# A change to a kernel

A Trainium2 kernel in raw Bass for eight cores. Each change is traced through the code before it is run; then its result is given, and at the end why.

## The reference

~~~python
import jax, jax.numpy as jnp
from jax import lax
D_MODEL = 1024
BATCH = 2
SEQ = 16384
DEPTH = 4
N_MIXERS = 2
N_A = (DEPTH + 1) // 2
N_B = DEPTH // 2
CONV_WIDTH = 31
CONV_INNER = D_MODEL
POOL_INNER = D_MODEL
POOL_WINDOWS = (2, 4, 8, 16)
POOL_GROUPS = len(POOL_WINDOWS)
POOL_GC = POOL_INNER // POOL_GROUPS
RMS_EPS = 1e-6
LN_EPS = 1e-5
def rmsnorm(x, g):
    xf = x.astype(jnp.float32)
    y = xf * lax.rsqrt(jnp.mean(xf * xf, axis=-1, keepdims=True) + RMS_EPS)
    return (y * g.astype(jnp.float32)).astype(x.dtype)
def layernorm(x, g, b):
    xf = x.astype(jnp.float32)
    mu = jnp.mean(xf, axis=-1, keepdims=True)
    var = jnp.mean(jnp.square(xf - mu), axis=-1, keepdims=True)
    y = (xf - mu) * lax.rsqrt(var + LN_EPS)
    return (y * g.astype(jnp.float32) + b.astype(jnp.float32)).astype(x.dtype)
def conformer_conv_branch(h, w_in, dw, dw_b, ln_g, ln_b, w_out):
    p = jnp.einsum('bsd,de->bse', h, w_in)
    a, b, z = jnp.split(p, 3, axis=-1)
    u = a * jax.nn.sigmoid(b)
    u = lax.conv_general_dilated(
        u, dw[:, None, :].astype(u.dtype), window_strides=(1,),
        padding=[(CONV_WIDTH - 1, 0)],
        dimension_numbers=('NWC', 'WIO', 'NWC'),
        feature_group_count=CONV_INNER) + dw_b
    u = layernorm(u, ln_g, ln_b)
    u = jax.nn.silu(u) * jax.nn.silu(z)
    return jnp.einsum('bse,ed->bsd', u, w_out)
def multiscale_pool_branch(h, w_in, w_grp, b_grp, scale, w_out):
    p = jnp.einsum('bsd,de->bse', h, w_in)
    u, z = jnp.split(p, 2, axis=-1)
    S = u.shape[1]
    uf = u.astype(jnp.float32)
    cs = jnp.pad(jnp.cumsum(uf, axis=1), ((0, 0), (1, 0), (0, 0)))
    pos = jnp.arange(S, dtype=jnp.int32) + 1
    outs = []
    for g, w in enumerate(POOL_WINDOWS):
        sl = slice(g * POOL_GC, (g + 1) * POOL_GC)
        csg = cs[:, :, sl]
        upper = csg[:, 1:]
        lower = jnp.pad(csg[:, :S + 1 - w], ((0, 0), (w - 1, 0), (0, 0)))
        count = jnp.minimum(pos, w).astype(jnp.float32)[None, :, None]
        d = (upper - lower) / count - uf[:, :, sl]
        outs.append(jnp.einsum('bsc,cd->bsd', d.astype(u.dtype), w_grp[g]))
    y = (jnp.concatenate(outs, axis=-1) + b_grp) * scale
    y = y * jax.nn.silu(z)
    return jnp.einsum('bse,ed->bsd', y, w_out)
def setup_inputs(seed: int = 0) -> dict:
    key = jax.random.key(seed)
    ks = jax.random.split(key, 16)
    D, EA, EB = D_MODEL, CONV_INNER, POOL_INNER
    nrm = jax.random.normal
    f32 = jnp.float32
    return {
        "x": nrm(ks[0], (BATCH, SEQ, D), f32),
        "norm_g": 1.0 + 0.05 * nrm(ks[1], (DEPTH, D), f32),
        "final_g": 1.0 + 0.05 * nrm(ks[2], (D,), f32),
        "conv_w_in": nrm(ks[3], (N_A, D, 3 * EA), f32) * D ** -0.5,
        "conv_dw": nrm(ks[4], (N_A, CONV_WIDTH, EA), f32) * CONV_WIDTH ** -0.5,
        "conv_dw_b": 0.02 * nrm(ks[5], (N_A, EA), f32),
        "conv_ln_g": 1.0 + 0.05 * nrm(ks[6], (N_A, EA), f32),
        "conv_ln_b": 0.02 * nrm(ks[7], (N_A, EA), f32),
        "conv_w_out": nrm(ks[8], (N_A, EA, D), f32) * EA ** -0.5,
        "pool_w_in": nrm(ks[9], (N_B, D, 2 * EB), f32) * D ** -0.5,
        "pool_w_grp": nrm(ks[10], (N_B, POOL_GROUPS, POOL_GC, POOL_GC), f32) * POOL_GC ** -0.5,
        "pool_b_grp": 0.02 * nrm(ks[11], (N_B, EB), f32),
        "pool_scale": 1.0 + 0.1 * nrm(ks[12], (N_B, EB), f32),
        "pool_w_out": nrm(ks[13], (N_B, EB, D), f32) * EB ** -0.5,
    }
def reference(x, norm_g, final_g, conv_w_in, conv_dw, conv_dw_b, conv_ln_g,
              conv_ln_b, conv_w_out, pool_w_in, pool_w_grp, pool_b_grp,
              pool_scale, pool_w_out):
    h = x
    for i in range(DEPTH):
        hn = rmsnorm(h, norm_g[i])
        j = i // N_MIXERS
        if i % N_MIXERS == 0:
            y = conformer_conv_branch(hn, conv_w_in[j], conv_dw[j], conv_dw_b[j],
                                      conv_ln_g[j], conv_ln_b[j], conv_w_out[j])
        else:
            y = multiscale_pool_branch(hn, pool_w_in[j], pool_w_grp[j], pool_b_grp[j],
                                       pool_scale[j], pool_w_out[j])
        h = h + y
    return rmsnorm(h, final_g)
~~~

## The kernel

This version passes the check below. Parts that the changes do not touch are left out, as marked.

~~~python
import numpy as np
import concourse.bass as bass
import concourse.mybir as mybir
from concourse.bass_utils import run_bass_kernel_spmd
from contextlib import ExitStack
F32 = mybir.dt.float32
BF16 = mybir.dt.bfloat16
ALU = mybir.AluOpType
AF = mybir.ActivationFunctionType
NCORES = 8
D = 1024
NQ = 8
SEQ = 16384
TOK_PER_CORE = 4096
HALO = 128
# ... lines 16 to 18 left out
NT = 3
P = 8
S = 176
TT = P * S
S0 = (0, 64, 128)
LEN = (64, 64, 48)
N = (512, 512, 384)
XOFF = (0, 4096, 8192)
# ... lines 27 to 29 left out
HC = 4
US = S + HC
NLAY = 4
NG = NLAY * NT
# ... lines 34 to 50 left out
def layer(g):
    return g // NLAY, g % NLAY, (g % NLAY) // 2
def is_conv(g):
    return (g % NLAY) % 2 == 0
def conv_no(g):
    return 2 * (g // NLAY) + (g % NLAY) // 2
RING = []
PLACE = {}
EVICT = {}
# ... lines 60 to 116 left out
SKIP_AB = {0: 32, 2: 80}
SKIP_ZO = {0: 64, 1: 80, 2: 112, 3: 128}
def lo(g, c):
    return SKIP_AB.get(g, 0) if c == 0 else 0
def zo(g, c):
    return SKIP_ZO.get(g, 0) if c == 0 else 0
def wab(g, c):
    return N[c] - lo(g, c)
def wzo(g, c):
    return N[c] - zo(g, c)
def zs(g):
    return SKIP_ZO.get(g, 0) // P
def lo_rms(t, L, c):
    if L == 4:
        return HALO if t == 0 and c == 0 else 0
    return lo(4 * t + L, c)
RMS = []
for _t in range(NT):
    if _t == 0:
        RMS += [(0, 0, c) for c in range(3)]
    RMS += [(_t, L, c) for L in range(1, 4) for c in range(3)]
    if _t + 1 < NT:
        RMS += [(_t + 1, 0, c) for c in range(3)]
# ... lines 140 to 145 stand in the diff
    nc = bass.Bass("TRN2", target_bir_lowering=False, dynamic_dma_scratch_size=8192)
    x_d = nc.dram_tensor("x", [128, NT, 8 * TT], F32, kind="ExternalInput").ap()
    w_d = nc.dram_tensor("w", [NW, 128, 1024], F32, kind="ExternalInput").ap()
# ... lines 149 to 152 left out
    out_d = nc.dram_tensor("out", [128, NT, 8 * TT], F32, kind="ExternalOutput").ap()
    vd = nc.dram_tensor("vd", [8, 8, 128, S], BF16, kind="Internal").ap()
    lnd = nc.dram_tensor("lnd", [2 * TT], F32, kind="Internal").ap()
    wps = nc.dram_tensor("wps", [2, 8, 128, 2, 512], BF16, kind="Internal").ap()
    with ExitStack() as es:
# ... lines 158 to 161 left out
        x_sb = [sb(f"x{c}", [128, NQ, N[c]], F32) for c in range(3)]
        slot = [sb(f"slot{i}", [128, NQ, 512], BF16) for i in range(4)]
        vreg = sb("vreg", [128, 8 * TT], BF16)
        creg = sb("creg", [128, 32 * US + 24 * S], BF16)
# ... lines 166 to 170 left out
        rbreg = sb("rb", [128, 2 * TT + 2 * S], F32)
        band = [sb(f"band{i}", [128, 8 * NJ * 8], F32) for i in range(3)]
        hist = [sb(f"hist{j}", [128, NQ, P, HC], BF16) for j in range(2)]
        prevT = [sb(f"prevT{j}", [128, D], BF16) for j in range(2)]
        prm = sb("prm_sb", [128, NPRM], F32)
        PM = sb("PM", [128, 13, 128], BF16)
# ... lines 177 to 180 left out
        ps = [es.enter_context(nc.psum_tensor(f"ps{i}", [128, 512], F32)) for i in range(8)]
        v_ch = vreg[:].rearrange("r (q p s) -> r q p s", q=NQ, p=P)
        uT = vreg[:].rearrange("r (b c) -> r b c", b=NB)
        def part(reg, a, n, k):
            return reg[:, a:a + n * k].rearrange("r (k n) -> r k n", k=k)
        u_sb = [part(creg, i * 8 * US, US, P) for i in range(2)]
        uph = [part(creg, (2 + i) * 8 * US, US, 8) for i in range(2)]
# ... lines 188 to 193 stand in the diff
        s2 = sq[:, 1, 0:2 * S].bitcast(F32)
        xp = [creg[:, 0:8192].bitcast(F32).rearrange("r (k n) -> r k n", k=NQ),
              cwreg[:, 0:8192].bitcast(F32).rearrange("r (k n) -> r k n", k=NQ),
              part(rbreg, 0, 384, NQ)]
        stage = slot[3][:].rearrange("r k n -> r (k n)").rearrange("r (i h c) -> r i h c", i=4, h=2)
        m_rms, m_p, m_conv, m_stat, m_pool = map(sem, ("m_rms", "m_p", "m_conv", "m_stat", "m_pool"))
        a_sq, a_lg, a_r, a_tanh, a_sz, a_uT, a_vsq, a_mu2, a_lnl, a_lnr, a_y, a_hi, a_ho = map(
            sem, ("a_sq", "a_lg", "a_r", "a_tanh", "a_sz", "a_uT", "a_vsq", "a_mu2", "a_lnl", "a_lnr", "a_y", "a_hi", "a_ho"))
        v_bs, v_hn, v_fin, v_u, v_ph, v_fold, v_var, v_nmr, v_n1, v_n2, v_gate, v_pg, v_add, v_x = map(
            sem, ("v_bs", "v_hn", "v_fin", "v_u", "v_ph", "v_fold", "v_var", "v_nmr", "v_n1", "v_n2", "v_gate", "v_pg",
# ... lines 204 to 209 left out
        d_x = [[sem(f"d_x{c}_{i}") for i in range(2)] for c in range(3)]
        d_o = [sem(f"d_o{c}") for c in range(3)]
        d_uph = [sem(f"d_uph{i}") for i in range(2)]
        d_vw = [sem(f"d_vw{i}") for i in range(2)]
        d_v = [sem(f"d_v{i}") for i in range(8)]
        d_xp = [sem(f"d_xp{c}") for c in range(3)]
        d_band = [sem(f"d_band{i}") for i in range(3)]
        d_prev = [sem(f"d_prev{j}") for j in range(2)]
# ... lines 218 to 221 left out
        def hn(g, c):
            return slot[(2 * g + c) % 4][:, :, 0:N[c]]
        def sz(g, c):
            return slot[(2 * g + c + 3) % 4][:, :, 0:N[c]]
        def ph(ap):
            return ap.rearrange("r (p s) -> r p s", p=P)
        def phases(ap):
            return ap.rearrange("r (s p) -> r p s", p=P)
        def intime(ap):
            return ap.rearrange("r (p s) -> r s p", p=P)
        def half(n):
            return tmp[n // 2 % 2][:, n % 2, :]
        def vv(g, e, c):
            return v_ch[:, e, :, S0[c] + zo(g, c) // P:S0[c] + LEN[c]]
        def vv2(g, e, c):
            return v_ch[:, e:e + 2, :, S0[c] + zo(g, c) // P:S0[c] + LEN[c]]
        def row2(g, i, c):
            r = rb[c][:, i, :].rearrange("r (p s) -> r p s", p=P)[:, :, zo(g, c) // P:]
# ... lines 240 to 245 stand in the diff
                if n >= 4:
                    kind, count = RING[n - 4]
# ... lines 248 to 254 left out
            def rms(t, L, c):
                n = rms_no(t, L, c)
                if n:
                    q.wait_ge(a_lg, n)
                if L % 2 == 1 and c == 0:
                    q.wait_ge(v_nmr, conv_no(4 * t + L - 1) + 1)
                q.wait_ge(a_sq, 8 * n + 8)
                a = lo_rms(t, L, c)
                for k in range(NQ):
                    mm = q.matmul(out=ps[7][:, a:N[c]], lhsT=ones[:], rhs=sq[:, k, a:N[c]],
                                  start=(k == 0), stop=(k == NQ - 1))
                mm.then_inc(m_rms, 1)
            def proj_ab(g, e, c):
                for part in range(2):
# ... lines 269 to 271 left out
                    for k in range(NQ):
                        if e == 0 and part == 0:
                            q.wait_ge(v_hn, hn_no(g, c) + k + 1)
                        mm = q.matmul(out=o[:, 0:wab(g, c)], lhsT=wr[:, w, k * 128:k * 128 + 128],
                                      rhs=hn(g, c)[:, k, lo(g, c):], start=(k == 0), stop=(k == NQ - 1))
                    mm.then_inc(m_p, 1)
            def conv(g, e):
# ... lines 279 to 282 left out
                q.wait_ge(d_uph[w], 128 * (4 * n + e // 2 + 1))
                a = zs(g)
                for h in range(4):
# ... lines 286 to 288 left out
                    if m >= 3:
                        q.wait_ge(v_ph, m - 2)
                    for gr in (2 * h, 2 * h + 1):
                        for i in range(NJ):
                            mm = q.matmul(out=ps[4 + m % 3][:, (gr % 2) * S + a:(gr % 2) * S + S],
# ... lines 294 to 296 left out
                    mm.then_inc(m_conv, 1)
            def stat(g, e):
# ... lines 299 to 306 left out
                for gr in range(8):
# ... lines 308 to 310 left out
                    mm = q.matmul(out=ps[7][:, S + a:2 * S], lhsT=PM[:, 12, :], rhs=sqph[:, gr, a:], start=False,
                                  stop=end, skip_group_check=True)
                mm.then_inc(m_stat, 1)
            def fold(j, k, h):
# ... lines 315 to 318 left out
                for gi in (2 * h, 2 * h + 1):
                    for kk in range(2):
                        mm = q.matmul(out=o[:, (gi % 2) * 256:(gi % 2) * 256 + 256],
# ... lines 322 to 325 left out
                mm.then_inc(m_p, 1)
            def proj_z(g, c, e):
# ... lines 328 to 330 left out
                for k in range(NQ):
                    mm = q.matmul(out=o[:, 0:wzo(g, c)], lhsT=wr[:, w, k * 128:k * 128 + 128],
                                  rhs=hn(g, c)[:, k, zo(g, c):], start=(k == 0), stop=(k == NQ - 1))
                mm.then_inc(m_p, 1)
            def proj_u(g, h, b):
# ... lines 336 to 340 left out
                for k in range(NQ):
                    if h == 0 and i == 0:
                        q.wait_ge(v_hn, hn_no(g, c) + k + 1)
                    w = wslot(g, "U", 4 * h + k // 2)
                    mm = q.matmul(out=o[:, :], lhsT=hn(g, c)[:, k, 128 * i:128 * i + 128],
                                  rhs=wr[:, w, (k % 2) * 512:(k % 2) * 512 + 512], start=(k == 0), stop=(k == NQ - 1))
                mm.then_inc(m_p, 1)
            def pool(g, c, e):
                t, L, j = layer(g)
                n = conv_no(g - 1)
                m = 24 * n + 8 * c + e
                if c == 0 and e == 0:
                    q.wait_ge(d_pm, 16)
                    q.wait_ge(v_ph, 32 * (n + 1))
                    q.wait_ge(a_uT, 22 * (n + 1))
                    if t:
                        q.wait_ge(d_prev[j], 16 * t)
# ... lines 358 to 360 left out
                for i in range(z // 128, LEN[c] // 16):
                    b = BLK.index((c, i))
# ... lines 363 to 375 stand in the diff
                    weights(g, "O", e)
                o, w = free_bank("o", g, c, e), wslot(g, "O", e)
                n = conv_no(g) if is_conv(g) else conv_no(g - 1)
                for k in range(NQ):
                    if e == 0:
                        if is_conv(g):
# ... lines 382 to 384 left out
                    rhs = vv(g, k, c) if is_conv(g) else sz(g, c)[:, k, 0:wzo(g, c)]
                    mm = q.matmul(out=o[:, 0:wzo(g, c)], lhsT=wr[:, w, k * 128:k * 128 + 128], rhs=rhs,
                                  start=(k == 0), stop=(k == NQ - 1))
                mm.then_inc(m_p, 1)
            q.wait_ge(g_const, 1)
            for g in range(NG):
                t, L, j = layer(g)
                if is_conv(g):
                    if g == 0:
                        rms(0, 0, 0)
# ... lines 395 to 403 stand in the diff
                    for e in range(2, NQ):
                        for c in range(3):
# ... lines 406 to 423 left out
                else:
                    for h in range(2):
                        for b in range(NB):
                            proj_u(g, h, b)
                            if h == 0 and b == 1:
                                rms(t, L, 2)
                    for c in range(3):
                        for e in range(NQ):
                            proj_z(g, c, e)
                            pool(g, c, e)
                            if L == 3 and t + 1 < NT:
                                if (c, e) == (1, 0):
                                    rms(t + 1, 0, 0)
                                if (c, e) == (2, 2):
                                    rms(t + 1, 0, 1)
# ... lines 439 to 447 stand in the diff
            def square_x(t, L, c, e):
                n, a = rms_no(t, L, c), lo_rms(t, L, c)
                if e == 0 and n:
                    q.wait_ge(m_rms, n)
                xk = x_sb[c]
                if L:
                    q.wait_ge(v_x, 24 * (4 * t + L - 1) + 8 * c + e + 1)
                elif t:
                    xk = xp[c]
                    q.wait_ge(d_xp[c], 16 * t)
                elif e % 4 == 0:
                    q.wait_ge(d_x[c][e // 4], 16)
                q.activation(out=sq[:, e, a:N[c]], in_=xk[:, e, a:], func=AF.Square).then_inc(a_sq, 1)
            def root(t, L, c):
                n, a = rms_no(t, L, c), lo_rms(t, L, c)
                q.wait_ge(m_rms, n + 1)
                if n >= 2:
                    tt, ll, cc = RMS[n - 2]
                    if ll < 4:
                        q.wait_ge(v_hn, hn_no(4 * tt + ll, cc) + 8)
                    else:
                        q.wait_ge(v_fin, 24 * tt + 8 * cc + 8)
                r = rr[n % 2][:, a:N[c]]
                q.activation(out=r, in_=ps[7][:, a:N[c]], func=AF.Ln, bias=epsr[:, 0:1], scale=1.0).then_inc(a_lg, 1)
                q.wait_ge(a_lg, n + 1)
                q.activation(out=r, in_=r, func=AF.Exp, bias=zero1[:, 0:1], scale=-0.5).then_inc(a_r, 1)
            def tanh_b(g, e, c):
                n, m = EVICT[("b", g, e, c)], wab(g, c)
                q.wait_ge(m_p, PLACE[("b", g, e, c)] + 1)
                if n > 4:
                    q.wait_ge(v_u, n - 4)
# ... lines 479 to 495 stand in the diff
                        q.wait_ge(d_st[i], 32 * (g // 2 + 1))
                q.wait_ge(m_p, PLACE[("z", g, c, e)] + 1)
                m = wzo(g, c)
                o, z = sz(g, c)[:, e, 0:m], bank("z", g, c, e)[:, 0:m]
                if is_conv(g):
                    o, z = ph(o), phases(z)
                q.activation(out=o, in_=z, func=AF.Silu).then_inc(a_sz, 1)
            def square_v(g, e):
                n = 8 * conv_no(g) + e
                q.wait_ge(v_ph, 4 * n + 4)
# ... lines 506 to 511 stand in the diff
                q.activation(out=s1[:, a:], in_=ps[7][:, a:S], func=AF.Square).then_inc(a_mu2, 1)
                q.wait_ge(v_var, n + 1)
# ... lines 514 to 519 left out
            def silu_v(g, c, e):
                j = layer(g)[2]
                m = 12 * conv_no(g) + 4 * c + e // 2
                q.wait_ge(v_n2, m + 1)
                q.activation(out=vv(g, e, c), in_=ph(tmp[m % 2][:, e % 2, 0:wzo(g, c)]), func=AF.Silu,
                             bias=pcol(P_LNB + j * 8 + e), scale=pcol(P_LNG + j * 8 + e)).then_inc(a_y, 1)
            def copy_u(g, h, b):
                q.wait_ge(m_p, PLACE[("u", g, h, b)] + 1)
                q.activation(out=uT[:, b, h * 512:h * 512 + 512], in_=bank("u", g, h, b)[:, :],
                             func=AF.Copy).then_inc(a_uT, 1)
            q.wait_ge(g_const, 1)
            q.wait_ge(d_prm, 16)
            for g in range(NG):
                t, L, j = layer(g)
                ahead = L == 3 and t + 1 < NT
                if g == 0:
                    for e in range(NQ):
                        square_x(0, 0, 0, e)
                    root(0, 0, 0)
                    for e in range(NQ):
                        square_x(0, 0, 1, e)
# ... lines 541 to 555 stand in the diff
                    for e in range(2, NQ):
                        if e == 2:
                            history_out(g, 0)
                        for c in range(3):
                            if c == 1:
                                history_out(g, e - 1)
# ... lines 562 to 568 stand in the diff
                        for e in range(NQ):
# ... lines 570 to 579 stand in the diff
                    for e in range(0, NQ, 2):
                        square_x(t, L + 1, 0, e)
                        square_x(t, L + 1, 0, e + 1)
# ... lines 583 to 586 left out
                else:
                    for h in range(2):
                        for b in range(NB):
                            copy_u(g, h, b)
                            if h == 0 and b == 1:
                                root(t, L, 2)
                    for c in range(3):
                        for e in range(NQ):
                            silu_z(g, c, e)
                            if ahead:
                                i = 8 * c + e
                                if i < 8:
                                    square_x(t + 1, 0, 0, i)
                                if i == 9:
                                    root(t + 1, 0, 0)
                                if 10 <= i < 18:
                                    square_x(t + 1, 0, 1, i - 10)
# ... lines 604 to 613 left out
                for c in range(1, 3):
# ... lines 615 to 618 left out
                    if c == 2 and ahead:
                        root(t, L + 1, 1)
            root(NT - 1, 4, 2)
        def vector_program(q):
            def norm(g, c, ks=range(NQ)):
                t, L, _ = layer(g)
                n, a = rms_no(t, L, c), lo(g, c)
                for k in ks:
                    if k == 0:
                        q.wait_ge(a_r, n + 1)
                    xk = xp[c] if L == 0 and t else x_sb[c]
                    q.scalar_tensor_tensor(out=hn(g, c)[:, k, a:], in0=xk[:, k, a:], scalar=pcol(P_GAIN + L * 8 + k),
                                           in1=rr[n % 2][:, a:N[c]], op0=ALU.mult, op1=ALU.mult).then_inc(v_hn, 1)
            def final(t, c, ks=range(NQ)):
                n, a = rms_no(t, 4, c), lo_rms(t, 4, c)
                for k in ks:
                    if k == 0:
                        q.wait_ge(a_r, n + 1)
                    xk = x_sb[c][:, k, a:]
                    q.scalar_tensor_tensor(out=xk, in0=xk, scalar=pcol(P_GAIN + 32 + k), in1=rr[n % 2][:, a:N[c]],
                                           op0=ALU.mult, op1=ALU.mult).then_inc(v_fin, 1)
            def next_norm(t, L, c, ks):
                if L == 3:
                    final(t, c, ks)
# ... lines 643 to 655 stand in the diff
            def evict_v(g, e):
                j, n, w, a = layer(g)[2], conv_no(g), e % 2, zs(g)
                if 8 * n + e >= 2:
                    q.wait_ge(m_stat, 8 * n + e - 1)
                    q.wait_ge(d_vw[w], 16 * (4 * n + e // 2))
                for h in range(4):
# ... lines 662 to 664 left out
                    q.tensor_tensor(out=vph[w][:, 2 * h:2 * h + 2, a:],
                                    in0=ps[4 + m % 3][:, 0:2 * S].rearrange("r (g s) -> r g s", g=2)[:, :, a:],
                                    in1=prm[:, c0:c0 + 2].unsqueeze(2).to_broadcast([128, 2, S - a]),
                                    op=ALU.add).then_inc(v_ph, 1)
# ... lines 669 to 676 left out
            def ln_var(g):
                n, a = conv_no(g), zs(g)
# ... lines 679 to 684 left out
            def shift(g, c, e):
                m = 12 * conv_no(g) + 4 * c + e // 2
                if e == 0:
                    q.wait_ge(d_ln[c], 16 * (conv_no(g) + 1))
                if c == 0:
                    q.wait_ge(d_v[e], 16 * (conv_no(g) + 1))
                    q.wait_ge(d_v[e + 1], 16 * (conv_no(g) + 1))
# ... lines 692 to 696 left out
                q.tensor_tensor(out=t4, in0=t4, in1=row2(g, 1, c), op=ALU.add).then_inc(v_n2, 1)
            def gate(g, c, e):
                m = 12 * conv_no(g) + 4 * c + e // 2
                q.wait_ge(a_y, 2 * m + 2)
                q.wait_ge(a_sz, EVICT[("z", g, c, e + 1)])
# ... lines 702 to 704 left out
            def pool_gate(g, c, e):
                j, m = layer(g)[2], 24 * conv_no(g - 1) + 8 * c + e
                q.wait_ge(m_pool, m + 1)
                q.wait_ge(a_sz, EVICT[("z", g, c, e)])
# ... lines 709 to 712 left out
            def add(g, c, e):
                z = zo(g, c)
                q.wait_ge(m_p, PLACE[("o", g, c, e)] + 1)
                if g % NLAY == 0 and g and e % 4 == 0:
                    q.wait_ge(d_x[c][e // 4], 16 * (g // NLAY + 1))
                o = bank("o", g, c, e)[:, 0:wzo(g, c)]
                xe = x_sb[c][:, e, z:]
                if is_conv(g):
                    xt = xe.rearrange("r (s p) -> r s p", p=P)
# ... lines 722 to 724 left out
                if z and z < HALO:
                    ins.then_inc(v_add, 1)
                    q.wait_ge(v_add, 8 * g + e + 1)
                    xh = x_sb[0][:, e, z:HALO]
# ... lines 729 to 735 left out
            for g in range(NG):
                t, L, j = layer(g)
                if is_conv(g):
                    if g == 0:
# ... lines 740 to 750 stand in the diff
                                final(t - 1, 1, range(4 * c, 4 * c + 4))
                            elif L == 0 and g and (c, e) in ((1, 1), (2, 0)):
                                final(t - 1, 2, range(4 * c - 4, 4 * c))
                            elif L and c == 0 and e == 1:
                                norm(g, 2, range(0, 4))
                            elif L and c == 1 and e == 0:
                                norm(g, 2, range(4, 8))
# ... lines 758 to 798 left out
        def gpsimd_program(q):
            def load(*key):
                n = PIECE[key]
                (src, i), place = PIECES[n][0], None
                if n >= NS:
                    q.wait_ge(m_p, PIECES[n - NS][1] + 1)
                if src == "w":
                    piece = w_d[i]
                else:
                    j, i = i
                    if key[0] < NLAY:
                        for k in range(4):
                            q.wait_ge(d_st[k], 32 * (j + 1))
                    piece = wps[j, i].rearrange("r k c -> r (k c)")
                q.dma_start(out=wr[:, n % NS, :], in_=piece).then_inc(d_w[n % NS], 16)
            def build(n, e):
                for h in range(2):
                    if 8 * n + e >= 2:
                        q.wait_ge(m_conv, 4 * (8 * n + e - 2) + 2 * h + 2)
                    if h == 0:
                        q.wait_ge(d_band[(8 * n + e) % 3], 16 * ((8 * n + e) // 3 + 1))
                    half_band = band[(8 * n + e) % 3][:, h * 4 * NJ * 8:(h + 1) * 4 * NJ * 8]
                    q.tensor_tensor(out=cw[2 * (e % 2) + h].rearrange("r g (c i) -> r g c i", i=P),
                                    in0=half_band.rearrange("r (g i) -> r g i", i=P).unsqueeze(2)
                                    .to_broadcast([128, 4 * NJ, 16, P]),
                                    in1=prm[:, P_DELTA:P_DELTA + 128].rearrange("r (c i) -> r c i", i=P).unsqueeze(1)
                                    .to_broadcast([128, 4 * NJ, 16, P]),
                                    op=ALU.mult).then_inc(g_cw, 1)
            def load_ab(g, e):
                load(g, "A", e, 0)
                load(g, "A", e, 1)
            load_ab(0, 0)
            q.memset(ones[:], 1.0 / D)
            q.memset(epsr[:], RMS_EPS)
            q.memset(zero1[:], 0.0)
            for j in range(2):
                q.memset(hist[j][:], 0.0)
            q.memset(x_sb[0][:, :, 0:SKIP_AB[0]], 0.0)
            for i in range(2):
                q.memset(u_sb[i][:, :, HC:HC + SKIP_AB[0] // P], 0.0)
            q.memset(rst, 0.0).then_inc(g_const, 1)
            q.wait_ge(d_prm, 16)
            q.wait_ge(d_x[0][1], 16)
            load_ab(0, 1)
            q.wait_ge(d_x[1][1], 16)
            load_ab(0, 2)
            load_ab(0, 3)
            q.dma_start(out=PM[:].rearrange("r a b -> r (a b)"), in_=pm_d[:]).then_inc(d_pm, 16)
            for g in range(NG):
                t, L, j = layer(g)
                more = g + 1 < NG
                if is_conv(g):
                    n = conv_no(g)
                    if g in (0, 2):
                        for i in range(8):
                            load(g, "F", i)
                        if g == 0:
                            q.wait_ge(v_hn, 8)
                            build(0, 0)
                        load(g, "F", 8)
                        load(g, "F", 9)
                        if g == 0:
                            q.wait_ge(v_hn, 24)
                            build(0, 1)
                        load_ab(g, 4)
                        load_ab(g, 5)
                        build(n, 2)
                        load_ab(g, 6)
# ... lines 867 to 883 stand in the diff
                            load_ab(g, 5)
                            q.wait_ge(v_hn, hn_no(g, 2) + 8)
                            q.wait_ge(v_fin, 24 * t)
                            build(n, 0)
                            build(n, 1)
# ... lines 889 to 893 left out
                        for e in range(4):
                            load(g, "Z", e)
                        for e in range(2, NQ):
                            for i in (2 * e, 2 * e + 1):
                                load(g, "ZO"[i // 8], i % 8)
                            build(n, e)
                    for i in range(8):
                        load(g + 1, "U", i)
                    for e in range(NQ):
                        load(g + 1, "Z", e)
                else:
                    n = conv_no(g - 1) + 1
                    if L == 1:
                        q.wait_ge(v_hn, hn_no(g, 2) + 8)
                        build(n, 0)
                        build(n, 1)
                    for e in range(NQ):
                        load(g, "O", e)
                    if more:
# ... lines 913 to 934 stand in the diff
                    q.wait_ge(g_cw, 2 * (m - 2))
                q.dma_start(out=band[m % 3][:], in_=band_d[n % 2, e]).then_inc(d_band[m % 3], 16)
            def shuffle_u(g, e):
                n, w = conv_no(g), e % 2
                if 8 * n + e >= 2:
                    q.wait_ge(m_conv, 4 * (8 * n + e - 1))
# ... lines 941 to 964 stand in the diff
                q.wait_ge(a_lnr, n + 1)
                off = [2 * P * S0[c] for c in range(3)]
                for c in range(3):
                    q.dma_start(out=lnd[off[c]:off[c] + 2 * N[c]].rearrange("(i p s) -> p i s", i=2, p=P),
                                in_=rst[0:8, :, S0[c]:S0[c] + LEN[c]]).then_inc(d_lnw[c], 16)
                q.wait_ge(v_n2, 12 * n)
                if n < 2:
                    q.wait_ge(v_fold, 16 * (n + 1))
                for c in range(3):
                    q.wait_ge(d_lnw[c], 16 * (n + 1))
                    q.dma_start(out=rb[c][:].rearrange("r i n -> r (i n)"),
                                in_=lnd[off[c]:off[c] + 2 * N[c]].partition_broadcast(128)).then_inc(d_ln[c], 16)
            def scale_rows(j):
                if j:
                    q.wait_ge(v_n2, 12)
                q.dma_start(out=rb[0][:].rearrange("r i n -> r (i n)"), in_=scr_d[j]).then_inc(d_sc, 16)
            def fold_out(j, k):
# ... lines 982 to 993 stand in the diff
            for g in range(NG):
                t, L, j = layer(g)
                if is_conv(g):
                    n = conv_no(g)
                    shuffle_u(g, 0)
                    shuffle_u(g, 1)
                    for e in range(2, NQ):
                        if e < 7:
                            load_band(n, e + 1)
                        if g in (0, 2) and e in (4, 5):
# ... lines 1004 to 1024 stand in the diff
                    if g == 1:
                        scale_rows(1)
                    if g + 1 < NG:
                        for e in range(3):
                            load_band(n, e)
                    if L == 3 and t + 1 < NT:
                        for e in range(6, 8):
                            q.wait_ge(d_v[e], 16 * n)
                        q.wait_ge(a_ho, 8 * n)
# ... lines 1034 to 1036 left out
                        prefetch_x(t + 1, 1)
                        q.wait_ge(v_n2, 12 * n)
                        prefetch_x(t + 1, 2)
# ... lines 1040 to 1051 stand in the diff
                q.wait_ge(d_prev[j], 16 * NT)
        with nc.Block() as block:
            @block.tensor
# ... lines 1055 to 1069 left out
def _prep_core_inputs(c, x, common):
    b, s0 = c // 4, (c % 4) * TOK_PER_CORE
    xc = np.zeros((NT * TT, D), np.float32)
# ... lines 1073 to 1159 left out
~~~

## The check

Each version is built for the chip and then run in the instruction-level simulator with its race detector on. The run must end, and the outputs must be finite and agree with the reference within bounds. A version can fail by a data race, a semaphore race, a deadlock, NaN or inf, wrong values, a read of memory that it has not written, or a refusal by the build. The simulator fills memory that was never written with NaN and refuses most reads of bytes that still belong to an earlier tile.

## Change 1, to the kernel above

~~~diff
--- before.py
+++ after.py
@@ -140,6 +140,11 @@
     RMS += [(_t, 4, c) for c in range(3)]
 def rms_no(t, L, c):
     return RMS.index((t, L, c))
+U_BUF = (0, 1, 2, 0, 1, 0, 1, 0)
+U_OLD = (7, 6, 2, 0, 1, 3, 4, 5)
+def u_old(n, e):
+    old = U_OLD[e]
+    return 8 * (n - (old >= e)) + old + 1
 def hn_no(g, c):
     return 8 * (3 * g + c)
 def build_program():
@@ -188,6 +193,7 @@
         vph = [part(creg, 32 * US + i * 8 * S, S, 8) for i in range(2)]
         sqph = part(creg, 32 * US + 16 * S, S, 8)
         cw = [part(cwreg, i * 4 * NJ * 128, 128, 4 * NJ) for i in range(4)]
+        u_sb.append(rbreg[:, 1024:1024 + 4 * US].bitcast(BF16).rearrange("r (p s) -> r p s", p=P))
         rb = [part(rbreg, 2 * P * S0[c], N[c], 2) for c in range(3)]
         rst = part(rbreg, 2 * TT, S, 2)
         s1 = sq[:, 0, 0:2 * S].bitcast(F32)
@@ -240,6 +246,19 @@
             return r.unsqueeze(1).to_broadcast([128, 2, P, wzo(g, c) // P])
         def bank(kind, *key):
             return ps[PLACE[(kind,) + key] % 4]
+        def load_x(q, t, c, i):
+            if t:
+                q.wait_ge(d_o[c], 32 * t)
+            a = SKIP_AB[0] if t == 0 and c == 0 else 0
+            src = x_d[:, t, XOFF[c]:XOFF[c] + 8 * N[c]].rearrange("r (k n) -> r k n", k=NQ)
+            q.dma_start(out=x_sb[c][:, 4 * i:4 * i + 4, a:],
+                        in_=src[:, 4 * i:4 * i + 4, a:]).then_inc(d_x[c][i], 16)
+        def store_x(q, t, c, i):
+            q.wait_ge(v_fin, 24 * t + 8 * c + 4 * i + 4)
+            a = HALO if t == 0 and c == 0 else 0
+            dst = out_d[:, t, XOFF[c]:XOFF[c] + 8 * N[c]].rearrange("r (k n) -> r k n", k=NQ)
+            q.dma_start(out=dst[:, 4 * i:4 * i + 4, a:],
+                        in_=x_sb[c][:, 4 * i:4 * i + 4, a:]).then_inc(d_o[c], 16)
         def tensor_program(q):
             def free_bank(kind, *key):
                 n = PLACE[(kind,) + key]
@@ -363,13 +382,13 @@
                     a = max(z - 128 * i, 0)
                     o = ps[4 + m % 3][:, 128 * i + a - z:128 * i + 128 - z]
                     kind = 2 if t == 0 and b == 1 else 0
-                    left = b > 0 or t > 0
+                    left = (b > 0 or t > 0) and a < 16
                     mm = q.matmul(out=o, lhsT=uT[:, b, e * 128:e * 128 + 128], rhs=PM[:, 4 * kind + e // 2, a:],
                                   start=True, stop=not left)
                     if left:
                         lt = uT[:, b - 1, :] if b else prevT[j][:, :]
-                        mm = q.matmul(out=o, lhsT=lt[:, e * 128:e * 128 + 128], rhs=PM[:, 4 + e // 2, a:],
-                                      start=False, stop=True)
+                        mm = q.matmul(out=o[:, 0:16 - a], lhsT=lt[:, e * 128:e * 128 + 128],
+                                      rhs=PM[:, 4 + e // 2, a:16], start=False, stop=True)
                 mm.then_inc(m_pool, 1)
             def proj_o(g, c, e):
                 if c == 0:
@@ -395,9 +414,9 @@
                     for c in range(3):
                         for e in range(2):
                             proj_ab(g, e, c)
-                            if g == 0 and c == 0:
-                                rms(0, 0, 1 + e)
-                            elif L == 0 and c == 0 and e == 1:
+                            if g == 0 and (c, e) in ((0, 0), (1, 0)):
+                                rms(0, 0, 1 + c)
+                            elif L == 0 and t and c == 0 and e == 1:
                                 rms(t - 1, 4, 2)
                             elif L and c == 0 and e == 0:
                                 rms(t, L, 2)
@@ -439,9 +458,9 @@
                 for c in range(3):
                     for e in range(NQ):
                         proj_o(g, c, e)
-                        if L == 3 and t + 1 < NT and (c, e) == (0, 3):
+                        if L == 3 and t + 1 < NT and (c, e) == (0, 5):
                             rms(t + 1, 0, 2)
-                        if c and e == (3 if L == 3 and t + 1 < NT else 1):
+                        if c and e == (3 if L == 3 and t + 1 < NT else 2 if c == 1 and is_conv(g) else 1):
                             rms(t, L + 1, c - 1)
             rms(NT - 1, 4, 2)
         def scalar_program(q):
@@ -479,17 +498,22 @@
                 q.activation(out=ph(half(n)[:, 0:m]), in_=phases(bank("b", g, e, c)[:, 0:m]), func=AF.Tanh,
                              scale=0.5).then_inc(a_tanh, 1)
             def history_in(g, e):
-                n, w, j = conv_no(g), e % 2, layer(g)[2]
+                n, j = conv_no(g), layer(g)[2]
                 if layer(g)[1] == 0 and g and e == 0:
                     q.wait_ge(v_hn, hn_no(g, 0) + 8)
-                if 4 * n + e // 2:
-                    q.wait_ge(d_uph[w], 128 * (4 * n + e // 2))
-                    q.wait_ge(a_ho, max(8 * n + e - 1, 0) if 8 * n + e >= 2 else 0)
-                q.activation(out=u_sb[w][:, :, 0:HC], in_=hist[j][:, e, :, :], func=AF.Copy).then_inc(a_hi, 1)
+                if layer(g)[1] == 0 and g and e == 2:
+                    q.wait_ge(v_hn, hn_no(g, 2) + 8)
+                if n and e == 2:
+                    q.wait_ge(v_n2, 12 * n)
+                m = u_old(n, e)
+                if m > 0:
+                    q.wait_ge(d_uph[(m - 1) % 2], 128 * ((m - 1) // 2 + 1))
+                    q.wait_ge(a_ho, m)
+                q.activation(out=u_sb[U_BUF[e]][:, :, 0:HC], in_=hist[j][:, e, :, :], func=AF.Copy).then_inc(a_hi, 1)
             def history_out(g, e):
-                w, j = e % 2, layer(g)[2]
+                j = layer(g)[2]
                 q.wait_ge(v_u, EVICT[("a", g, e, 2)])
-                q.activation(out=hist[j][:, e, :, :], in_=u_sb[w][:, :, S:S + HC], func=AF.Copy).then_inc(a_ho, 1)
+                q.activation(out=hist[j][:, e, :, :], in_=u_sb[U_BUF[e]][:, :, S:S + HC], func=AF.Copy).then_inc(a_ho, 1)
             def silu_z(g, c, e):
                 if g in (0, 2) and c == 0 and e == 0:
                     for i in range(4):
@@ -506,6 +530,23 @@
                 q.wait_ge(m_stat, n)
                 a = zs(g)
                 q.activation(out=sqph[:, :, a:], in_=vph[e % 2][:, :, a:], func=AF.Square).then_inc(a_vsq, 1)
+            def v_out(g, e):
+                n, w, a = conv_no(g), e % 2, zs(g)
+                q.wait_ge(v_ph, 4 * (8 * n + e) + 4)
+                q.dma_start(out=vd[e].rearrange("g r s -> r g s")[:, :, a:],
+                            in_=vph[w][:, :, a:]).then_inc(d_vw[w], 16)
+            def v_in(g, e):
+                n, w, a = conv_no(g), e % 2, zs(g)
+                q.wait_ge(d_vw[w], 16 * (4 * n + e // 2 + 1))
+                if e == 0 and g:
+                    t, L, j = layer(g)
+                    q.wait_ge(m_pool, 24 * n)
+                    if L == 0:
+                        q.wait_ge(d_prev[1], 16 * t)
+                    else:
+                        q.wait_ge(d_prev[0], 16 * (t + 1))
+                q.dma_start(out=v_ch[:, e, :, a:],
+                            in_=vd[e].rearrange("g (c p) s -> (g c) p s", p=P)[:, :, a:]).then_inc(d_v[e], 16)
             def ln_root(g):
                 n, a = conv_no(g), zs(g)
                 q.wait_ge(m_stat, 8 * n + 8)
@@ -541,15 +582,17 @@
                 if is_conv(g):
                     history_in(g, 0)
                     history_in(g, 1)
+                    if g == 0:
+                        root(0, 0, 1)
                     for c in range(3):
                         for e in range(2):
                             tanh_b(g, e, c)
-                            if g == 0 and c == 0:
-                                root(0, 0, 1 + e)
-                                if e == 0:
-                                    for k in range(NQ):
-                                        square_x(0, 0, 2, k)
-                            elif L == 0 and c == 0 and e == 1:
+                            if g == 0 and (c, e) == (0, 0):
+                                for k in range(NQ):
+                                    square_x(0, 0, 2, k)
+                            elif g == 0 and (c, e) == (0, 1):
+                                root(0, 0, 2)
+                            elif L == 0 and t and c == 0 and e == 1:
                                 root(t - 1, 4, 2)
                             elif L and c == 0 and e == 0:
                                 root(t, L, 2)
@@ -562,7 +605,13 @@
                             if c == 0:
                                 history_in(g, e)
                             tanh_b(g, e, c)
+                            if c == 1:
+                                if e >= 3:
+                                    v_in(g, e - 3)
+                                if L == 0 and t:
+                                    store_x(q, t - 1, (e - 2) // 2, e % 2)
                         square_v(g, e - 2)
+                        v_out(g, e - 2)
                     history_out(g, 7)
                     ys = [(c, e) for c in range(3) for e in range(NQ)]
                     for c in range(3):
@@ -570,10 +619,18 @@
                             silu_z(g, c, e)
                             if c == 0 and e == 0:
                                 square_v(g, 6)
+                                v_out(g, 6)
+                                v_in(g, 5)
                             if c == 0 and e == 1:
                                 square_v(g, 7)
+                                v_out(g, 7)
                             if c == 0 and e == 3:
                                 ln_root(g)
+                                v_in(g, 6)
+                                v_in(g, 7)
+                            i = 8 * c + e - 12
+                            if L == 0 and t and i >= 0 and i % 2 == 0:
+                                load_x(q, t, i // 4, i // 2 % 2)
                             if 8 * c + e >= 11:
                                 silu_v(g, *ys[8 * c + e - 11])
                     silu_v(g, 1, 5)
@@ -643,13 +700,15 @@
                 else:
                     norm(4 * t + L + 1, c, ks)
             def make_u(g, e, c):
-                n, w, m = EVICT[("b", g, e, c)], e % 2, 8 * conv_no(g) + e
+                n, m = EVICT[("b", g, e, c)], u_old(conv_no(g), e)
                 width = wab(g, c)
-                if c == 0 and m >= 2:
-                    q.wait_ge(d_uph[w], 128 * (m // 2))
-                    q.wait_ge(a_ho, m - 1)
+                if c == 0 and m > 0:
+                    q.wait_ge(d_uph[(m - 1) % 2], 128 * ((m - 1) // 2 + 1))
+                    q.wait_ge(a_ho, m)
+                if c == 0 and e == 2 and lo(g, c):
+                    q.memset(u_sb[2][:, :, HC:HC + lo(g, c) // P], 0.0)
                 q.wait_ge(a_tanh, n)
-                q.scalar_tensor_tensor(out=u_sb[w][:, :, HC + S0[c] + lo(g, c) // P:HC + S0[c] + LEN[c]],
+                q.scalar_tensor_tensor(out=u_sb[U_BUF[e]][:, :, HC + S0[c] + lo(g, c) // P:HC + S0[c] + LEN[c]],
                                        in0=ph(half(n)[:, 0:width]), scalar=1.0,
                                        in1=phases(bank("a", g, e, c)[:, 0:width]), op0=ALU.add,
                                        op1=ALU.mult).then_inc(v_u, 1)
@@ -740,11 +799,15 @@
                         norm(g, 0)
                     elif L == 0:
                         final(t - 1, 0, range(0, 5))
+                    if g == 0:
+                        norm(g, 1, range(0, 2))
                     for c in range(3):
                         for e in range(2):
                             make_u(g, e, c)
-                            if g == 0 and c == 0:
-                                norm(g, 1 + e)
+                            if g == 0 and (c, e) == (0, 0):
+                                norm(g, 1, range(2, 8))
+                            elif g == 0 and (c, e) == (1, 0):
+                                norm(g, 2)
                             elif L == 0 and g and c == 0 and e == 0:
                                 final(t - 1, 0, range(5, 8))
                             elif L == 0 and g and (c, e) in ((0, 1), (1, 0)):
@@ -867,17 +930,17 @@
                         build(n, 3)
                         build(n, 4)
                         load_ab(g, 7)
+                        load(g, "Z", 0)
+                        load(g, "Z", 1)
+                        build(n, 5)
+                        for e in range(2, 5):
+                            load(g, "Z", e)
+                        build(n, 6)
+                        for e in range(5, 8):
+                            load(g, "Z", e)
+                        build(n, 7)
                         for e in range(NQ):
-                            load(g, "Z", e)
-                        build(n, 5)
-                        for e in range(4):
                             load(g, "O", e)
-                        build(n, 6)
-                        load(g, "O", 4)
-                        load(g, "O", 5)
-                        build(n, 7)
-                        load(g, "O", 6)
-                        load(g, "O", 7)
                     else:
                         if L == 0:
                             load_ab(g, 4)
@@ -913,22 +976,9 @@
                         for e in range(4):
                             load_ab(g + 1, e)
         def sync_program(q):
-            def load_x(t, c, i):
-                if t:
-                    q.wait_ge(d_o[c], 32 * t)
-                a = SKIP_AB[0] if t == 0 and c == 0 else 0
-                src = x_d[:, t, XOFF[c]:XOFF[c] + 8 * N[c]].rearrange("r (k n) -> r k n", k=NQ)
-                q.dma_start(out=x_sb[c][:, 4 * i:4 * i + 4, a:],
-                            in_=src[:, 4 * i:4 * i + 4, a:]).then_inc(d_x[c][i], 16)
             def prefetch_x(t, c):
                 q.dma_start(out=xp[c].rearrange("r k n -> r (k n)"),
                             in_=x_d[:, t, XOFF[c]:XOFF[c] + 8 * N[c]]).then_inc(d_xp[c], 16)
-            def store_x(t, c, i):
-                q.wait_ge(v_fin, 24 * t + 8 * c + 4 * i + 4)
-                a = HALO if t == 0 and c == 0 else 0
-                dst = out_d[:, t, XOFF[c]:XOFF[c] + 8 * N[c]].rearrange("r (k n) -> r k n", k=NQ)
-                q.dma_start(out=dst[:, 4 * i:4 * i + 4, a:],
-                            in_=x_sb[c][:, 4 * i:4 * i + 4, a:]).then_inc(d_o[c], 16)
             def load_band(n, e):
                 m = 8 * n + e
                 if m >= 3:
@@ -941,24 +991,7 @@
                 q.wait_ge(a_hi, 8 * n + e + 1)
                 q.wait_ge(v_u, EVICT[("a", g, e, 2)])
                 for gr in range(8):
-                    q.dma_start(out=uph[w][:, gr, :], in_=u_sb[w][16 * gr:16 * gr + 16, :, :]).then_inc(d_uph[w], 16)
-            def v_out(g, e):
-                n, w, a = conv_no(g), e % 2, zs(g)
-                q.wait_ge(v_ph, 4 * (8 * n + e) + 4)
-                q.dma_start(out=vd[e].rearrange("g r s -> r g s")[:, :, a:],
-                            in_=vph[w][:, :, a:]).then_inc(d_vw[w], 16)
-            def v_in(g, e):
-                n, w, a = conv_no(g), e % 2, zs(g)
-                q.wait_ge(d_vw[w], 16 * (4 * n + e // 2 + 1))
-                if e == 0 and g:
-                    t, L, j = layer(g)
-                    q.wait_ge(m_pool, 24 * n)
-                    if L == 0:
-                        q.wait_ge(d_prev[1], 16 * t)
-                    else:
-                        q.wait_ge(d_prev[0], 16 * (t + 1))
-                q.dma_start(out=v_ch[:, e, :, a:],
-                            in_=vd[e].rearrange("g (c p) s -> (g c) p s", p=P)[:, :, a:]).then_inc(d_v[e], 16)
+                    q.dma_start(out=uph[w][:, gr, :], in_=u_sb[U_BUF[e]][16 * gr:16 * gr + 16, :, :]).then_inc(d_uph[w], 16)
             def ln_rows(g):
                 n = conv_no(g)
                 q.wait_ge(v_nmr, n + 1)
@@ -982,12 +1015,10 @@
                 q.wait_ge(v_fold, 2 * (8 * j + k) + 2)
                 q.dma_start(out=wps[j, k // 2::4, :, k % 2, :].rearrange("h r c -> r h c"),
                             in_=stage[:, (8 * j + k) % 4, :, :]).then_inc(d_st[k % 4], 16)
-            load_x(0, 0, 0)
-            load_x(0, 0, 1)
             q.dma_start(out=prm[:], in_=prm_d[:]).then_inc(d_prm, 16)
-            for c in range(1, 3):
+            for c in range(3):
                 for i in range(2):
-                    load_x(0, c, i)
+                    load_x(q, 0, c, i)
             for e in range(3):
                 load_band(0, e)
             scale_rows(0)
@@ -1004,21 +1035,6 @@
                             for k in range(4 * e - 16, 4 * e - 12):
                                 fold_out(j, k)
                         shuffle_u(g, e)
-                        if e >= 3:
-                            v_in(g, e - 3)
-                        v_out(g, e - 2)
-                        if L == 0 and t and e == 3:
-                            for c in range(1, 3):
-                                for i in range(2):
-                                    store_x(t - 1, c, i)
-                        if L == 0 and t and e >= 5:
-                            for i in range(2):
-                                load_x(t, e - 5, i)
-                    v_in(g, 5)
-                    v_out(g, 6)
-                    v_in(g, 6)
-                    v_out(g, 7)
-                    v_in(g, 7)
                     ln_rows(g)
                 else:
                     n = conv_no(g - 1) + 1
@@ -1040,12 +1056,12 @@
                     q.wait_ge(m_pool, 24 * (n - 1) + 8)
                     q.wait_ge(a_uT, 22 * n)
                     q.dma_start(out=prevT[j][:, :], in_=uT[:, NB - 1, :]).then_inc(d_prev[j], 16)
-                    if L == 3:
-                        for c in range(2 if t == NT - 1 else 1):
+                    if g == NG - 1:
+                        for c in range(2):
                             for i in range(2):
-                                store_x(t, c, i)
+                                store_x(q, t, c, i)
             for i in range(2):
-                store_x(NT - 1, 2, i)
+                store_x(q, NT - 1, 2, i)
             for c in range(3):
                 q.wait_ge(d_o[c], 32 * NT)
             for j in range(2):
~~~

### Trace

1. Hunks in order.
- `U_BUF`, `U_OLD`, `u_old`: the buffer of each e, and the count of shuffles that must precede its reuse.
- `u_sb.append(rbreg[:, 1024:1024 + 4 * US]...)`: a third u buffer inside `rbreg`.
- `load_x`/`store_x` hoisted, taking a queue; semaphores `d_x`, `d_o`.
- `pool`: the left matmul is cut to 16 columns of `ps[4 + m % 3]`.
- Tensor: `rms` moves at g=0, at `proj_o` (0,5), and at e=2 for c=1 on conv layers.
- Scalar: `history_in/out` use `U_BUF`; `v_out`, `v_in`, `store_x`, `load_x` now issue here; g=0 roots move.
- Vector: `make_u` waits, a memset of `u_sb[2]`, g=0 norms move.
- GpSimd: builds 5 to 7 move among the Z/O loads.
- Sync: the moved DMAs are removed; the last tile's stores stay.

2. Size of `u_sb[2]`. US = 180, so 4*180 = 720 fp32 = 1440 bf16 = 8*180. It covers fp32 1024..1743. `rb[0]` is 0..1023, `rb[1]` 1024..2047, `rb[2]` 2048..2815, `rst` from 2816, `xp[2]` 0..3071. It overlaps only `rb[1]` and `xp[2]`; `scale_rows` writes `rb[0]` alone. No new memory.

3. Reuse counts. Buffers by e are 0,1,2,0,1,0,1,0. Previous users: e=3 after 0, 4 after 1, 5 after 3, 6 after 4, 7 after 5, next 0 after 7, next 1 after 6, next 2 after 2. `U_OLD` agrees. For n=1: e=0 gives m=8, `d_uph[1]` >= 512; e=1 gives 7, `d_uph[0]` >= 512; e=2 gives 3, `d_uph[0]` >= 256; e=3 gives 9, `d_uph[0]` >= 640; e=7 gives 14, `d_uph[1]` >= 896. Each is the full 128 per shuffle. For n=0, e=0..2 give m <= 0, no earlier user.

4. Can the `a_ho` waits block? `history_in` e=3 needs 8n+1, and `history_out(g, 0)` stands at the top of e=2. e=4 needs 8n+2, issued at e=2, c=1. e=5 needs 8n+4, issued at e=4, c=1; e=7 needs 8n+6, issued at e=6. Each producer precedes its wait on the scalar queue. Shuffle 3, wanted at e=5, needs conv 1, which belongs to iteration 3. No cycle.

5. Does `u_sb[2]` collide with `rb[1]`? Entering: `history_in` waits `v_n2` >= 12*n at e=2; each conv layer makes 12 increments, so all shifts have read `rb`. The vector write follows those shifts on its own queue, and every `gate` waits `a_y`, which waited `v_n2`. Leaving: `ln_rows` waits `a_lnr`. The shuffle's read reaches it through `d_uph`, conv, `v_ph`, the statistics. The `history_out(g, 2)` read is covered because `history_in(g, 5)` waits `a_ho` >= 8n+4 on scalar before `ln_root`. Closed.

6. Does it collide with `xp[2]`? In tile t, layer 0, `history_in` at e=2 waits `hn_no(g, 2) + 8`, so norm has read all of `xp[2]`; norm itself waited `a_r`, behind the squares. The vector writes come after that norm through `a_tanh`: `make_u` waits for the tanh of e=2, which stands behind `history_in`'s wait on scalar. Refill: `prefetch_x(t + 1, 2)` follows `a_ho` >= 8*n and `v_n2` >= 12*n. Closed.

7. Are all bytes of `u_sb[2]` written before the shuffle? Columns 0..3 come from `history_in`, 4..179 from three `make_u` calls. At g=0, `lo` is 32, so the memset covers 4 columns; at g=2, `lo` is 80 and it covers 10. Elsewhere `lo` is 0. The shuffle waits a later `v_u` of the same vector queue; the Trainium skill's VectorE page says a next op does not start until the pipe empties. No NaN from stale `rb` bits.

8. `v_out`/`v_in` on scalar. `v_out(e-2)` ends iteration e, `v_in(e-3)` sits in iteration e at c=1: at e=3, `v_in(0)` follows `v_out(0)` from e=2. Tail: `v_out(6)`, `v_in(5)`, `v_out(7)`, `v_in(6)`, `v_in(7)`. Each `d_vw[w]` wait meets the latest increment on that w, and `v_out(e+2)` is never issued earlier than `v_in(e)`. `evict_v(e)` wants `d_vw` of e-2; it also wants `m_stat` of e-2, fed by `square_v` at the same place, so no new cycle. `v_in(0)` keeps its `m_pool` and `d_prev` waits. The sync work behind `d_prev` needs only earlier scalar work in its printed waits. `vd` rewriting follows `shift`, which waited `d_v`.

9. `store_x` on scalar: e=2..7 gives (0,0),(0,1),(1,0),(1,1),(2,0),(2,1). The printed finals for tile t-1 stand within the e<2 part of vector's loop, so `v_fin` is reachable. `load_x` at 8c+e = 12,14,..,22 gives the same six pairs, waiting `d_o[c]` >= 32*t, both halves. Could scalar stall at 22 while vector waits in `add`? `add(g, 0, .)` needs `proj_o`, which follows all z projections in tensor order. The c=0 loads are at 12 and 14, before z is finished. `silu_v` at 21 needs the c=1 shift of e=2; vector's exact order there is left out. Nothing printed closes a cycle. The last tile stores c=0,1 at `g == NG - 1` and c=2 afterwards: 32*NT per c. SP's increments on `d_o` follow ACT's through the `load_x` wait, `d_x`, `add` and `final`.

10. g=0 start. Tensor: rms 0, `proj_ab(0,0)`, rms 1, `proj_ab` e=1, then c=1 e=0, rms 2. Scalar: root 1 before the first tanh, squares of c=2 (`m_rms` >= 2), tanh e=1, root 2. Vector: norm 0, two rows of norm 1 (`a_r` >= 2), `make_u`, rows 2..7, `make_u` e=1, then c=1 e=0, norm 2. rms 1 needs only `a_sq` 16, `a_lg` 1 and `proj_ab(0,0)`. `proj_ab` c=1 takes rows after the first `make_u`; its banks 0 and 1 are freed by that `make_u` and tanh. rms 2 follows it without tanh c=1. No cycle. `v_hn` order stays 8, 16, 24.

11. `proj_o` moves. (0,5) reuses the bank of o(0,1), freed by `add(0,1)`. `norm` for c=2 of the next tile writes slot 2 = `sz(3,1)`, so it cannot legally precede `proj_o` c=1. c=1, e=2 reuses o(0,6), freed by a c=0 add. Vector's interleaving there is left out; no cycle in what is printed.

12. GpSimd: the load sequence Z0..7, O0..7 is unchanged; only builds come earlier. Build 7 needs conv 5, which needs no Z piece. The ring counts hold.

13. `pool` narrowing. The widest window is 16, so the left block reaches columns 0..14 only; 16 columns suffice. a > 0 happens only at g=1, b=0, t=0, a=80, where `left` was already false. The narrowed matmul has start=False on columns just written by start=True, so bits are set and it adds. Columns 16..127 are complete after the first matmul. Does the open group on a wider slice matter? By the Trainium skill's PSUM page, `last_mm` has no observable effect, and a synchronised read of a partial sum is allowed. A check of group extents is not shown, and the verdict does not rest on it.

14. Weighing. No fault follows from the printed lines. The riskiest new access is `u_sb[2]` over `rb[1]` and `xp[2]`, closed by `q.wait_ge(v_n2, 12 * n)`, the `hn_no(g, 2) + 8` wait, and the `a_ho` wait in `history_in(g, 5)` ahead of `a_lnr`. What remains is the unseen vector order around `add`, and group checking in `pool`. The forecast is a pass.

Verdict before the run: it passes the check (chance of passing: 80 in 100).

### Result

The version passed the check. It also gave the right result on a Trainium2 chip.

## Why change 1 passed

A near version produced NaN or inf:

~~~text
NonfiniteError: rb has 16 nan elements, 0.06944444444444445%
~~~

From that version to this one:

~~~diff
--- before.py
+++ after.py
@@ -706,4 +706,6 @@
                     q.wait_ge(d_uph[(m - 1) % 2], 128 * ((m - 1) // 2 + 1))
                     q.wait_ge(a_ho, m)
+                if c == 0 and e == 2 and lo(g, c):
+                    q.memset(u_sb[2][:, :, HC:HC + lo(g, c) // P], 0.0)
                 q.wait_ge(a_tanh, n)
                 q.scalar_tensor_tensor(out=u_sb[U_BUF[e]][:, :, HC + S0[c] + lo(g, c) // P:HC + S0[c] + LEN[c]],
@@ -896,5 +898,5 @@
                 q.memset(hist[j][:], 0.0)
             q.memset(x_sb[0][:, :, 0:SKIP_AB[0]], 0.0)
-            for i in range(3):
+            for i in range(2):
                 q.memset(u_sb[i][:, :, HC:HC + SKIP_AB[0] // P], 0.0)
             q.memset(rst, 0.0).then_inc(g_const, 1)
~~~

The likeliest break was the third u buffer, a bf16 view of bytes that `rb` also holds. `shuffle_u` copies all 8*180 columns, but `make_u` for c=0 starts `lo(g, c) // P` columns late: 4 at g=0, 10 at g=2. `q.memset(u_sb[2][:, :, HC:HC + lo(g, c) // P], 0.0)`, run at e=2 of each such layer, writes them after the last use of those bytes as `rb[1]`.

The near version zeroed `u_sb[2]` once, at the start, and 4 columns only. That suffices at g=0. `ln_rows` of that layer then fills `rb[1]`, so at g=2 columns 4 to 13 hold fp32 rows read as bf16 halves; the low half of a finite fp32 can be a NaN pattern. The message fits: 16 at 0.0694% makes 23040 elements, which is 16*8*180, one shuffle DMA. One NaN in each of 16 partitions fits rows broadcast to all partitions. The message does not name the layer, but by `SKIP_AB` only g=0 and g=2 skip columns, and at g=0 the start memset fills them, so it is g=2.

In the kernel before the change both u buffers lay in `creg`, off the `rb` bytes. The rule comes from the code: bytes that another tensor has written since the last fill need their fill again in every layer whose producer skips them and whose shuffle copies them.

The trace in hindsight. Step 7 decided it: it counted 4 columns at g=0 and 10 at g=2 and closed with "No NaN from stale `rb` bits", the near version's failure. Its support is thin: the VectorE page calls the drain no visibility fence; what serves is that the shuffle waits on a later `v_u`, with other Vector ops in between. Step 14 ranked the overlap ordering first and left the memset out. Steps 4, 9 and 11 leaned on left-out lines (where `conv` is called, the vector order around `add`). The pass settles those doubts for the simulator's check, and the chip run gave the right result too.

To carry over. When a buffer moves onto bytes that another tensor reuses, check that columns a producer skips are filled again in every layer that skips them after that tensor has written there, at that layer's width, and not once at the start.
